# A change to a kernel

A Trainium2 kernel in raw Bass. Each change is traced through the code before it is run; then its result is given, and at the end why.

## The inputs

From the reference program:

~~~python
D_MODEL = 1024
BATCH = 1
SEQ = 256
DEPTH = 2
DEC_BATCH = 8
DEC_SEQ = 16
PAST_LEN = 128
CHUNK = 64
Q_BLOCK = 128
N_EVEN = (DEPTH + 1) // 2
N_ODD = DEPTH // 2
FOX_HEADS = 8
FOX_HD = 64
RET_HEADS = 4
RET_DK = 64
RET_DV = 128
ROPE_BASE = 10000.0
CONV_W = 31
CONV_CH = D_MODEL
N_GROUPS = 4
EXP_PER_GROUP = 8
TOP_K = 2
D_EXPERT = 256
EPS = 1e-6
FOX_W = FOX_HEADS * FOX_HD
RET_QK_W = RET_HEADS * RET_DK
RET_V_W = RET_HEADS * RET_DV
MIX_IN = 3 * FOX_W + FOX_HEADS + 2 * RET_QK_W + 2 * RET_V_W
MIX_OUT = FOX_W + RET_V_W
kernel_name = "hybrid_stream_encoder_step"
F32 = jnp.float32
_drawn_inputs = setup_inputs
def setup_inputs(seed: int = 0) -> dict:
    key = jax.random.key(seed)
    ks = list(jax.random.split(key, 32))
    def nrm(i, shape, scale):
        return scale * jax.random.normal(ks[i], shape, F32)
    return {
        'x_prompt': nrm(0, (BATCH, SEQ, D_MODEL), 1.0),
        'x_sample': nrm(1, (DEC_BATCH, DEC_SEQ, D_MODEL), 1.0),
        'cache_fox_k': nrm(2, (N_EVEN, DEC_BATCH, PAST_LEN, FOX_HEADS, FOX_HD), 1.0),
        'cache_fox_v': nrm(3, (N_EVEN, DEC_BATCH, PAST_LEN, FOX_HEADS, FOX_HD), 1.0),
        'cache_fox_logf': jax.nn.log_sigmoid(2.0 + nrm(4, (N_EVEN, DEC_BATCH, PAST_LEN, FOX_HEADS), 1.0)),
        'state_ret': nrm(5, (N_EVEN, DEC_BATCH, RET_HEADS, RET_DK, RET_DV), 0.5),
        'cache_conv': nrm(6, (N_ODD, DEC_BATCH, CONV_W - 1, CONV_CH), 0.5),
        'norm_mix': 1.0 + nrm(7, (DEPTH, D_MODEL), 0.02),
        'norm_ffn': 1.0 + nrm(8, (DEPTH, D_MODEL), 0.02),
        'w_in_mix': nrm(9, (N_EVEN, D_MODEL, MIX_IN), D_MODEL ** -0.5),
        'b_forget': 2.0 + nrm(10, (N_EVEN, FOX_HEADS), 0.5),
        'fox_q_gain': 1.0 + nrm(11, (N_EVEN, FOX_HD), 0.02),
        'fox_k_gain': 1.0 + nrm(12, (N_EVEN, FOX_HD), 0.02),
        'ret_gn_gain': 1.0 + nrm(13, (N_EVEN, RET_V_W), 0.02),
        'w_out_mix': nrm(14, (N_EVEN, MIX_OUT, D_MODEL), MIX_OUT ** -0.5),
        'w_pw1': nrm(15, (N_ODD, D_MODEL, 2 * CONV_CH), D_MODEL ** -0.5),
        'b_pw1': nrm(16, (N_ODD, 2 * CONV_CH), 0.02),
        'w_dw': nrm(17, (N_ODD, CONV_W, CONV_CH), CONV_W ** -0.5),
        'b_dw': nrm(18, (N_ODD, CONV_CH), 0.02),
        'conv_ln_g': 1.0 + nrm(19, (N_ODD, CONV_CH), 0.02),
        'conv_ln_b': nrm(20, (N_ODD, CONV_CH), 0.02),
        'w_pw2': nrm(21, (N_ODD, CONV_CH, D_MODEL), CONV_CH ** -0.5),
        'w_router_group': nrm(22, (DEPTH, D_MODEL, N_GROUPS), D_MODEL ** -0.5),
        'b_router_group': nrm(23, (DEPTH, N_GROUPS), 0.01),
        'w_router_expert': nrm(24, (DEPTH, D_MODEL, N_GROUPS * EXP_PER_GROUP), D_MODEL ** -0.5),
        'b_router_expert': nrm(25, (DEPTH, N_GROUPS * EXP_PER_GROUP), 0.01),
        'w_exp_gate': nrm(26, (DEPTH, N_GROUPS, EXP_PER_GROUP, D_MODEL, D_EXPERT), D_MODEL ** -0.5),
        'w_exp_up': nrm(27, (DEPTH, N_GROUPS, EXP_PER_GROUP, D_MODEL, D_EXPERT), D_MODEL ** -0.5),
        'w_exp_down': nrm(28, (DEPTH, N_GROUPS, EXP_PER_GROUP, D_EXPERT, D_MODEL), D_EXPERT ** -0.5),
    }
def setup_inputs(seed=0):
    import zlib
    import numpy as np
    out = dict(_drawn_inputs(seed))
    spreads = {}
    factors = {'fox_q_gain': 3.047, 'fox_k_gain': 3.114, 'conv_ln_b': 4.158}
    for name, (base, spread) in spreads.items():
        noise = np.random.default_rng([zlib.crc32(name.encode()), seed]).standard_normal(out[name].shape)
        drawn = base * np.exp(spread * noise) if base else spread * noise
        out[name] = __import__('jax').numpy.asarray(drawn.astype(out[name].dtype))
    for name, factor in factors.items():
        out[name] = (out[name] * factor).astype(out[name].dtype)
    return out
~~~

## The kernel

This version passes the check below. Parts that the changes do not touch are left out, as marked.

~~~python
import itertools
from contextlib import ExitStack
import numpy as np
import concourse.bass as bass
from concourse import mybir
F32 = mybir.dt.float32
F32R = mybir.dt.float32r
I32 = mybir.dt.int32
ALU = mybir.AluOpType
ACT = mybir.ActivationFunctionType
AXX = mybir.AxisListType.X
P = 128
D = 1024
KD = D // P
NT = 3
TOK = NT * P
SEQ, NS, LS, PAST = 256, 8, 16, 128
FH, FD = 8, 64
RH, RK, RV = 4, 64, 128
# ... lines 20 to 29 left out
NP = NE // 2
MAXWIN = TOK // CAP
EPS = 1e-6
STATE_STORES = 2
CONV_STORES = 2
NEG = -1e30
NBLK = TOK // LS
PBLK = SEQ // LS
STRIP = 32
NSTRIP = P // STRIP
ROUNDS = (3, 3, 2, 3, 2, 3, 3, 4)
PE_TAPS = [r * NSTRIP for r in ROUNDS]
UNIT = 2048
LO, HI, SLOTS = 6, 12, 18
RINGS = ((17, 6, 7, 8, 16, 9, 15, 14, 13, 12, 10, 11, 0, 1, 2, 3, 4, 5), (6, 7, 8, 9, 10, 11, 12, 13, 14, 15, 16, 17, 0, 1, 2, 3, 4, 5))
LOADS = 6 * NE // 2
HALF = LOADS // 2
NEEDED = [q for p in range(HALF // 6 - 1) for q in list(range(6 * p, 6 * p + 4)) + ([6 * p - 2, 6 * p - 1] if p else [])]
NEEDED += [HALF + n for n in (-8, -7, -6, -5, -4, -3, -2, -1)]
def place(q):
    return q % HALF % SLOTS
# ... lines 51 to 57 stand in the diff
DVE_MIXED = ("ff_abs", "lf_ready", "kd_ready", "qd_ready", "mixr_ready")
def gammas():
    return 1.0 - 2.0 ** (-5.0 - np.arange(RH, dtype=np.float64))
def layout(parts):
    at, n = {}, 0
    for name, width in parts:
        at[name] = (n, n + width)
        n += width
    return at, n
CONSTS, CONST_W = layout([
    ("ident", P), ("tri", P), ("strict", P), ("ones", P), ("blk", P), ("mask", 2 * P), ("smask", TOK), ("suffix", P), ("cos", NT * 32), ("sin", NT * 32), ("iota", 2 * CAP), ("wins", MAXWIN - 1), ("tie", EPG),
    ("onesd", P), ("eps", 1), ("strip", STRIP), ("tid", NT)])
RCONSTS, RCONST_W = layout([
    ("dec_p", RH * P), ("dec_s", RH * P), ("kdec_p", RH), ("kdec_s", 2 * RH), ("qdec_p", RH * P),
    ("qdec_s", RH * P)])
SMALL, SMALL_W = layout([("gains", 4 * KD), ("wr", 2 * KD * NR), ("br", 2 * NR), ("smt", 40), ("wdt", KD * CONV_W), ("gq", 1)])
MIXC, MIXC_W = layout([("clf", NS * FH), ("wf", KD * STRIP), ("gk", FD), ("bf", FH)])
ORDER = (6, 7, 8, 9, 0, 1, 2, 3, 4, 5, 10, 11)
ITEMS = 2 * FH
N_IN = MIX // UCOL
N_A = N_IN + 2 + 4
# ... lines 79 to 84 left out
def constants():
# ... lines 86 to 113 left out
    put("eps", np.full((P, 1), EPS))
    put("tid", np.stack([p + P * t - EMPTY for t in range(NT)], 1))
# ... lines 116 to 128 left out
    half = (p // RK)[:, None, None]
    putr("qdec_s", np.where(par[None, None, :] == half, np.stack([gg ** (idx + 1.0) for gg in g], 0)[None], 0.0))
# ... lines 131 to 152 left out
def build(nc, a, o):
    with ExitStack() as ctx:
        sems = {}
        def S(name):
            if name not in sems:
                sems[name] = ctx.enter_context(nc.semaphore(name))
            return sems[name]
# ... lines 160 to 169 left out
        X = keep("X", [P, NT, D])
# ... lines 171 to 187 left out
        C = {n: cst[:, x0:x1] for n, (x0, x1) in CONSTS.items()}
# ... lines 189 to 255 left out
        Y = under_m("Y", [P, 2, D])
# ... lines 257 to 269 left out
        IDX = rm("IDX", [P, NP, 2], I32)
# ... lines 271 to 274 left out
        YB = [[slot[at + t][:, :].rearrange("p (c n) -> p c n", c=2) for t in range(NT)] for at in (6, 6)]
# ... lines 276 to 293 left out
        PS = nc.alloc_psum_tensor("PS", [P, 8, 512], F32)
        experts = a["experts"]
        rows = [nc.dram_tensor(f"rows{lay}", [TOK, D], F32, kind="Internal").ap() for lay in range(2)]
        outs = [nc.dram_tensor(f"outs{lay}", [2 * TOK, D], F32, kind="Internal").ap() for lay in range(2)]
# ... lines 298 to 310 left out
        def _(sp):
# ... lines 312 to 314 left out
            for t in range(NT):
                sp.dma_start(X[:, t, :], a["x_tok"][:, t, :]).then_inc(S(f"tile_moved{t}"), 16)
# ... lines 317 to 319 left out
            for i in range(1, N_A):
# ... lines 321 to 325 left out
                elif i < N_IN + 2:
# ... lines 327 to 332 left out
            def expert_load(lay, q, half=0):
                sp.dma_start(slot[RINGS[lay][place(q)]][:, :], experts[bass.ds(half * HALF + (lay * LOADS + q), 1), :, :].rearrange("o p n -> p (o n)")).then_inc(
# ... lines 335 to 340 left out
            def outs_back(lay, u):
                sp.wait_ge(S("scattered"), u * SENT + SENT)
                for t in range(NT):
                    sp.dma_start(YB[lay][t], outs[lay].rearrange("(c t p) n -> t p c n", c=2, p=P)[t]).then_inc(
                        S(f"tile_moved{t}"), 16)
            def expert_loads(lay, extra0):
# ... lines 347 to 352 left out
                with sp.Fori(1, n * 2 + 2) as half:
                    for q in NEEDED:
                        freed(b + half * (NP // 2), q - SLOTS if q >= SLOTS else q + SLOTS * (laps(q) - 1) - HALF)
                        expert_load(lay, q, half % 2)
# ... lines 357 to 383 left out
            for i in range(12):
                if i < 4:
                    sp.wait_ge(S("gu_done"), b1 * 4 - 11 + i)
                elif i < LO:
# ... lines 388 to 397 left out
                if i == LO - 1:
# ... lines 399 to 402 left out
                    sp.wait_ge(S("x_done"), NT)
# ... lines 404 to 417 left out
            for t in range(NT):
                sp.wait_ge(S("x_done"), NT + t + 1)
                sp.dma_start(o["y"][:, t, :], X[:, t, :]).then_inc(S(f"tile_moved{t}"), 16)
# ... lines 421 to 423 left out
        def _(pool):
# ... lines 425 to 436 left out
            nc.gpsimd.memset(Z, 0.0).then_inc(S("pool_set"), 1)
            pool.wait_ge(S("pool_set"), 1)
            for lay in range(2):
                for t in range(2 * NT):
                    store(outs[lay][P * t:P * (t + 1), :], Z, "zeroed")
            dve_mixed(pool, "kd_ready")
            pool.wait_ge(S("ret_tr"), NT)
            nc.gpsimd.memset(QT[FD:FD + 1, :, :], 1.0).then_inc(S("pool_set"), 1)
# ... lines 445 to 451 left out
            pool.dma_start(KT[FD:FD + 1, :, :], CR[0:FH, :]).then_inc(S("kt_row"), 16)
            pool.wait_ge(S("y_done"), RH)
            pool.wait_ge(S("stored"), 16 * STATE_STORES)
            pool.dma_start(KTC[0:FD, :, :, :], a["k_past"]).then_inc(S("kc_in"), 16)
            pool.dma_start(KTC[FD:FD + 1, :, :, :].rearrange("o h b n -> o (h b) n"),
                           CT[0:NS * FH, :]).then_inc(S("kc_in"), 16)
            pool.wait_ge(S("k_ready"), NT)
            store(o["fox_k_prompt"][0].rearrange(tiles, p=P), pj(EVERY, slice(0, 2), KO, VO), "mix_stored")
            store(o["fox_k_sample"][0].rearrange(flat), pj(EVERY, 2, KO, VO), "mix_stored")
            pool.wait_ge(S("pj_ready"), 28)
            store(o["fox_v_prompt"][0].rearrange(tiles, p=P), pj(EVERY, slice(0, 2), VO, RQO), "mix_stored")
            pool.wait_ge(S("pj_ready"), 36)
            store(o["fox_v_sample"][0].rearrange(flat), pj(EVERY, 2, VO, RQO), "mix_stored")
            store(o["conv_kept"], a["cache_conv"][0, :, LS:HIST, :], "mix_stored")
            def reached(name, n):
                pool.wait_ge(S(name), n)
                pool.sem_inc(S("pool_step"), 1)
            def gather(lay, b, u, p):
                past(pool, "rows_tr", b * 2 + (2 * lay + (2 * (p - 1) if p >= 2 else 0)))
                reached("idx_read", u * UNITS + (lay + 1 + (p + 1 if p >= 2 else 0)))
# ... lines 472 to 481 stand in the diff
                    pool.wait_ge(S("x_mixed"), 2 * NT * lay + 2 * t + 2)
                    pool.dma_start(rows[lay][P * t:P * (t + 1), :], X[:, t, :]).then_inc(S("rows_in"), 16)
                pool.wait_ge(S("rows_in"), 16 * NT * (lay + 1))
                b0, u0 = layer_base(lay, extra0)
# ... lines 486 to 491 stand in the diff
                    b, u = b0 + w * NP, u0 + w
                    for p in range(NP):
                        if p < NP - 1:
# ... lines 495 to 502 stand in the diff
            store(o["conv_prompt"], U[:, :, PBLK - 1, LS:LS + HIST])
            pool.wait_ge(S("unew_ready"), KD)
            store(o["conv_new"], UN[:, :, :])
            moe(1, extra0)
            pool.wait_ge(S("stored"), 16 * (STATE_STORES + CONV_STORES))
            pool.wait_ge(S("mix_stored"), 16 * 7)
        @block.tensor
        def _(pe):
            mm = nc.tensor.matmul
            def full(seg, i):
                before = N_A // LO if seg == "c" else 0
                first = 1 if i % LO == 0 else 0
                pe.wait_ge(S(f"full{i % LO}"), 16 * (before + i // LO + 1 - first))
            pieces = iter(enumerate(PIECES))
            def in_bank(n):
                return (6, 7, 0, 1)[n] if n < 4 else 6 + n % 2
            def dense_in(m):
                for n, (pos, t) in itertools.islice(pieces, m):
                    w = dense(pos)
                    if t == 0 and n:
# ... lines 523 to 531 left out
            def filler(bank, times, tile, cols):
                for _ in range(times):
                    mm(PS[:, bank, 0:cols], tile[:, 0:P], tile[:, 0:cols], start=True, stop=True, skip_group_check=True)
# ... lines 535 to 538 left out
            for half in range(2):
                for j in range(4):
                    k = 4 * half + j
                    last = mm(PS[STRIP * j:STRIP * (j + 1), 5, 0:TOK], WF[:, k, :], HT[:, k, :], start=half == 0,
                              stop=half == 1, skip_group_check=True, tile_position=(0, STRIP * j))
# ... lines 544 to 559 left out
            def ret_scores(h):
# ... lines 561 to 568 left out
                for t in range(NT):
                    tt = slice(P * t, P * (t + 1))
                    last = mm(PS[:, h % 2, tt], QRT[0:RK, RH + h, tt], QRT[0:RK, h, tt], start=True, stop=True)
# ... lines 572 to 578 left out
            def ret_out(h):
# ... lines 580 to 589 left out
                bank = 4 + h % 2
                mm(PS[:, bank, 0:P], SD[:, h % 2, 0:P], v[0], start=True, stop=True)
                mm(PS[:, bank, P:2 * P], SD[:, h % 2, P:2 * P], v[1], start=True, stop=False)
                mm(PS[:, bank, P:2 * P], QD1[0:RK, h, :], S1[0:RK, h, 0, :], start=False, stop=True)
                out = PS[:, bank, 2 * P:3 * P]
# ... lines 595 to 716 left out
            def fox_mixed_transposes(t):
# ... lines 718 to 720 left out
                elif t == 1:
# ... lines 722 to 724 left out
                bank = 7 if t < 2 else 2
                for k in range(4):
                    last = nc.tensor.transpose(PS[:, bank, P * k:P * (k + 1)], pj(EVERY, t, QO + P * k, QO + P * (k + 1)), ident)
                last.then_inc(S("mf_tr"), 1)
            def ret_projected(n):
# ... lines 730 to 732 left out
                elif n in (2, 3):
                    pe.wait_ge(S("r_added"), n)
                elif n == 4:
                    pe.wait_ge(S("mf_ready"), 2)
                elif n == 5:
# ... lines 738 to 746 left out
            def out_half(seg, first, lhs, lay, t, h, parts=None):
# ... lines 748 to 750 left out
                elif lay == 0 and i < 2:
                    pe.wait_ge(S("r_added"), 5 + i)
                elif lay == 0:
# ... lines 754 to 773 left out
            pe.wait_ge(S("pool_set"), 2)
            scores(0)
            for i in range(ITEMS + 1):
# ... lines 777 to 786 left out
                elif i == 7:
                    ret_mixed_transposes(0)
                elif i == 8:
                    ret_mixed_transposes(1)
                    ret_mixed_transposes(2)
                elif i == 9:
                    ret_projected(0)
                elif i == 10:
                    ret_projected(1)
                elif i in (11, 12):
                    fox_mixed_transposes(i - 11)
                    ret_projected(i - 9)
                elif i in (13, 14):
                    ret_projected(i - 9)
                elif i >= 15:
                    fox_projected(0, i - 15)
            def project_out(lay, half):
                def token_transposes(t, h):
                    pe.wait_ge(S("x_mixed"), 2 * NT * lay + 2 * t + h + 1)
                    pe.wait_ge(S("hm_dve" if h else "hm_act"), NT * lay + t)
                    for k in range(4 * h, 4 * h + 4):
                        last = nc.tensor.transpose(PS[:, 4 + h, P * (k % 4):P * (k % 4 + 1)], X[:, t, P * k:P * (k + 1)], ident)
# ... lines 809 to 825 left out
                if lay:
                    half(0, 0)
                    half(0, 1)
                half(1, 0)
# ... lines 830 to 833 left out
                half(1, 1)
# ... lines 835 to 841 left out
                half(2, 0)
# ... lines 843 to 845 left out
                half(2, 1)
# ... lines 847 to 852 left out
            def moe(lay, extra0):
                def first_rows(ts):
                    for k in range(KD):
                        for t in ts:
                            last = mm(PS[:, k // 4, P * (k % 4):P * (k % 4 + 1)], X[:, t, P * k:P * (k + 1)],
# ... lines 858 to 869 left out
                def looked_up(b, u, p, unit, cols):
# ... lines 871 to 875 left out
                    elif unit == 0:
                        pe.wait_ge(S("gates_ready"), lay + 1)
                    elif unit == NP:
                        pe.wait_ge(S("gt_ready"), u + 1)
                    past(pe, "idx_read", u * UNITS + (lay + (1 + max(unit - 1, 0) if unit >= 0 else 0)))
                    for t in range(NT):
                        for e in range(2):
                            last = mm(PS[CAP * e:CAP * (e + 1), 6 + unit % 2, 0:n], G[:, p % 2, 2 * t + e, :],
                                      TB[:, t, 2 * (p % NP) + e, cols], start=t == 0, stop=t == NT - 1, skip_group_check=True)
                    last.then_inc(S("idx_done"), 1)
                def rows_transposed(b, u, p):
                    pe.wait_ge(S("xg_ready"), b * 2 + (2 * lay + 2 * p))
                    if p % 2:
                        pe.wait_ge(S("gathered1"), u * (8 * NP) + 16 * (lay + p // 2 + 1))
                    else:
                        pe.wait_ge(S("gathered0"), u * (8 * NP) + 16 * (p // 2))
                    for k in range(KD):
                        last = nc.tensor.transpose(PS[:, k // 4, P * (k % 4):P * (k % 4 + 1)], XGT[:, p % 2, P * k:P * (k + 1)],
                                                   ident)
                        if k % 4 == 3:
                            last.then_inc(S("rows_tr"), 1)
                def full_unit(u, q):
                    n = laps(q)
                    pe.wait_ge(S(f"ex_full{place(q)}"),
                               u * (16 * 2 * n) + 16 * (n * (q // HALF) + q % HALF // SLOTS + 1))
# ... lines 901 to 908 stand in the diff
                            pe.wait_ge(S("xg_ready"), b * 2 + (2 * lay + 2 * p + k // 4 + 1))
                        if k % 2 == 0:
                            full_unit(u, q)
                        w = slot[RINGS[lay][place(q)]][:, :].rearrange("p (k e n) -> p k e n", k=2, e=2)
                        for e in range(2):
                            last = mm(PS[CAP * e:CAP * (e + 1), 2 + p % 2, :], XG[:, p % 2, k, CAP * e:CAP * (e + 1)],
                                      w[:, k % 2, e, :], start=k == 0, stop=k == KD - 1, skip_group_check=True)
                        if k % 2:
                            last.then_inc(S("gu_done"), 1)
                def hidden_transposed(b, p):
                    pe.wait_ge(S("hid_ready"), b + (p + 1))
                    for j in range(2):
                        last = nc.tensor.transpose(PS[:, 2 + p % 2, P * j:P * (j + 1)], HT2[:, p % 2, P * j:P * (j + 1)],
                                                   ident)
                    last.then_inc(S("hid_tr"), 1)
                def down(b, u, p):
                    pe.wait_ge(S("hidT_ready"), b + (p + 1))
                    if p:
                        pe.wait_ge(S("y_ready"), b + p)
                    for j in range(2):
                        q = 6 * p + 4 + j
                        full_unit(u, q)
                        w = slot[RINGS[lay][place(q)]][:, :].rearrange("p (e n) -> p e n", e=2)
                        for n in range(2):
                            for e in range(2):
                                last = mm(PS[CAP * e:CAP * (e + 1), 4 + n, :], HID[:, p % 2, j, e, :],
                                          w[:, e, 512 * n:512 * (n + 1)], start=j == 0, stop=j == 1,
                                          skip_group_check=True)
                    last.then_inc(S("d_done"), 1)
                comb_bank = (6, 2, 4)
                def slots_transposed(u):
                    pe.wait_ge(S("idx_read"), u * UNITS + (lay + NP))
                    for t in range(NT):
                        last = nc.tensor.transpose(PS[:, 6, P * t:P * (t + 1)],
# ... lines 943 to 950 stand in the diff
                               start=True, stop=True).then_inc(S("comb_done"), 1)
                def x_transposes(ts, ks):
                    for k in ks:
                        for t in ts:
                            last = nc.tensor.transpose(PS[:, k, P * t:P * (t + 1)], X[:, t, P * k:P * (k + 1)], ident)
                        if 2 in ts:
                            last.then_inc(S("tr_done"), 1)
                def x_transposed(after):
                    pe.wait_ge(S("x_done"), after)
                    if after < NT:
                        x_transposes((after - 1,), range(6))
                    else:
                        x_transposes((2,), range(6))
                        x_transposes((0, 1, 2), (6, 7))
                b0, u0 = layer_base(lay, extra0)
                pe.wait_ge(S("g_ready"), b0 + (2 * lay + 1))
                first_rows((2,))
                looked_up(b0, u0, 1, -1, slice(1, 3))
                pe.wait_ge(S("steps_known"), lay + 1)
                n = pe.value_load(NW[0:1, lay:lay + 1], min_val=0, max_val=MAXWIN - 1)
                with pe.Fori(0, n + 1) as w:
                    b, u = b0 + w * NP, u0 + w
                    for p in range(NP):
                        if p == NP - 1:
                            down(b, u, p - 1)
                        gate_up(b, u, p, 0)
                        if p == 0:
                            looked_up(b, u, 0, 0, slice(0, 4))
                            looked_up(b, u, 1, 1, slice(0, 4, 3))
                        gate_up(b, u, p, 1)
                        if p + 1 < NP:
                            rows_transposed(b, u, p + 1)
                        looked_up(b, u, p + 2, p + 2, slice(0, 4) if p + 2 < NP else slice(1, 3))
                        if p == NP - 3:
                            slots_transposed(u)
                        if 1 <= p < NP - 1:
                            down(b, u, p - 1)
# ... lines 988 to 994 stand in the diff
                pe.wait_ge(S("gathered1"), (u0 + n) * (8 * NP) + (8 * NP + 16 * (lay + 1)))
                if lay == 0:
                    x_transposed(NT)
                return n
            extra0 = moe(0, 0)
            pe.wait_ge(S("dn_ready"), 1)
            for t in range(NT):
                last = mm(PS[:, t, TOK:TOK + P], C["ones"], DN[:, t, :], start=True, stop=True)
            last.then_inc(S("rb_done"), 1)
            def glu_half(c, g):
                m, cc = divmod(c, 2)
                if cc == 0:
                    full("c", 2 * m + g)
                if c >= 2 and g == 0:
                    pe.wait_ge(S("u_ready"), c - 1)
                w = dense(2 * m + g)
                for k in range(KD):
                    if c == g == 0:
                        pe.wait_ge(S("hc_ready"), k + 1)
                    last = mm(PS[:, 2 * (c % 2) + g, 0:TOK], w[:, k, P * cc:P * (cc + 1)], HC[:, k, :],
# ... lines 1015 to 1017 left out
            def taps(c):
# ... lines 1019 to 1022 left out
                elif c:
# ... lines 1024 to 1076 left out
        def _(act):
            q = InOrder(act, S("act_step"))
            A = nc.scalar.activation
            def preload(func):
                q.settle()
                q.link(A(stat[:, 13:14], C["eps"], func))
            def square(n, t, dst):
                q.do(A(dst, X[:, t, :], ACT.Square, accum_out=norms[:, n, t:t + 1]))
            def rms(n, t0, t1):
                q.settle()
                q.link(A(norms[:, n, 3 + t0:3 + t1], norms[:, n, t0:t1], ACT.Sqrt, scale=1.0 / D,
                         bias=C["eps"] if n else stat[:, 14:15]), S("rms_ready"))
# ... lines 1089 to 1145 left out
            q.link(A(SM[:, 0:12], SM[:, 0:12], ACT.Sqrt, scale=1.0 / RV, bias=C["eps"]), S("act_mixed"))
# ... lines 1147 to 1152 left out
            q.link(A(stat[:, 12:13], C["eps"], ACT.Copy), S("act_mixed"))
            evacuate(2)
            act.wait_ge(S("qk_sumsq"), 1)
            q.link(A(MS[:, :], MS[:, :], ACT.Sqrt, scale=1.0 / FD, bias=C["eps"]), S("qk_rms"))
# ... lines 1157 to 1164 left out
            q.link(A(MS[:, :], MS[:, :], ACT.Sqrt, scale=1.0 / FD, bias=C["eps"]), S("qk_rms"))
# ... lines 1166 to 1184 left out
            def fox_mixed(t):
                act.wait_ge(S("mf_tr"), t + 1)
                bank = 7 if t < 2 else 2
                q.do(A(HT[:, 0:4, P * t:P * (t + 1)], PS[:, bank, :].rearrange("p (k n) -> p k n", n=P), ACT.Copy),
# ... lines 1189 to 1213 left out
            def moe(lay, extra0):
# ... lines 1215 to 1228 left out
                act.wait_ge(S("rstd_ready"), (NT + 1) * (lay + 1))
                q.do(A(TB[:, :, :, 2], bc(norms[:, gain, 6:9], 2, NE), ACT.Copy))
                q.settle()
                q.link(A(stat[:, 12:13], C["eps"], ACT.Copy), S("tb_ready"))
                preload(ACT.Exp)
                act.wait_ge(S("gl_centred"), 2 * lay + 1)
                q.link(A(E4[:, :, :], E4[:, :, :], ACT.Exp), S("gl_exp"))
                act.wait_ge(S("gl_centred"), 2 * lay + 2)
                q.link(A(R8[:, 21:24], R8[:, 18:21], ACT.Exp), S("gl_exp"))
                preload(ACT.Silu)
                def silu(b, u, p):
                    act.wait_ge(S("gu_done"), b * 4 + (4 * p + 4))
                    act.wait_ge(S("idx_read"), u * UNITS + (lay + 2 + p))
                    if p:
                        act.wait_ge(S("hid_ready"), b + p)
                    A(SG[:, :], PS[:, 2 + p % 2, 0:FE], ACT.Silu, scale=SC[:, p, 0:1]).then_inc(S("silu_ready"), 1)
                def hidden_out(b, p):
                    act.wait_ge(S("hid_tr"), b + (p + 1))
                    A(HID[:, p % 2, :, :, :].rearrange("p j e n -> p (j e n)"), PS[:, 2 + p % 2, 0:FE], ACT.Copy
                      ).then_inc(S("hidT_ready"), 1)
# ... lines 1249 to 1256 stand in the diff
                act.wait_ge(S("steps_known"), lay + 1)
                n = act.value_load(NW[0:1, lay:lay + 1], min_val=0, max_val=MAXWIN - 1)
                with act.Fori(0, n + 1) as w:
                    b, u = b0 + w * NP, u0 + w
                    for p in range(NP):
                        if p == NP - 1:
                            y_out(b, u, p - 1)
                        silu(b, u, p)
                        if 1 <= p < NP - 1:
                            y_out(b, u, p - 1)
                        hidden_out(b, p)
                    y_out(b, u, NP - 1)
                    act.wait_ge(S("scattered"), u * SENT + SENT)
                return n
            extra0 = moe(0, 0)
            preload(ACT.Sqrt)
            for t in range(NT):
                act.wait_ge(S("x_done"), t + 1)
                square(2, t, SQC[:, t, :])
            rms(2, 0, NT)
# ... lines 1277 to 1289 left out
            for c in range(KD):
# ... lines 1291 to 1294 left out
                q.link(A(stat[:, 12:13], C["eps"], ACT.Copy), S("uhist_ready"))
# ... lines 1296 to 1302 left out
                for half in range(2):
                    q.do(A(RS[:, c % 2, 2 * half:2 * half + 2, :], PS[:, 4 + 2 * half:6 + 2 * half, 0:TOK], ACT.Copy))
                q.settle()
                q.link(A(stat[:, 12:13], C["eps"], ACT.Copy), S("strips_out"))
                if c + 2 == KD:
                    sigmoids(c + 1)
                elif c + 2 < KD:
# ... lines 1310 to 1318 left out
            for cols in (slice(0, P), slice(P, TOK)):
                q.do(A(VR[:, cols], PS[:, 1, cols], ACT.Sqrt, bias=C["eps"]), S("cstd_ready"))
# ... lines 1321 to 1330 left out
        def _(dve):
            q = InOrder(dve, S("dve_step"))
            V = nc.vector
            def tt(out, in0, in1, op, sem=None):
                q.link(V.tensor_tensor(out, in0, in1, op), sem)
# ... lines 1336 to 1353 left out
            for lay in range(2):
                tt(WR[:, lay, :, :], WR[:, lay, :, :], bc(GC[:, 2 * lay + 1, :], 2, NR), ALU.mult, S("wr_ready"))
# ... lines 1356 to 1358 left out
            tt(FF[:, :, :], FF[:, :, :], bc(BF[:, :], 1, NT), ALU.add)
# ... lines 1360 to 1363 left out
            def rotate(t):
# ... lines 1365 to 1372 left out
                q.link(V.tensor_tensor(RT[:, t, :, RK // 2:RK], T1[:, t], T2[:, t], ALU.add))
# ... lines 1374 to 1378 left out
            tt(LF[:, :, :], FF[:, :, :], LT[:, :, :], ALU.subtract, S("dve_mixed"))
            dve.wait_ge(S("ret_in"), 16)
            for t in range(2):
                tt(KDP[:, t], RT[:, t, RH:2 * RH, :], bc(RC["kdec_p"], 2, RK), ALU.mult)
            for par in range(2):
                tt(KDS[:, :, par, :], RT[:, 2, RH:2 * RH, :],
# ... lines 1385 to 1391 left out
            tt(QD1[0:RK], QRT[0:RK, 0:RH, P:2 * P], RC["qdec_p"][0:RK].rearrange("p (h n) -> p h n", h=RH), ALU.mult)
            act_mixed(dve, "qd2_in")
            tt(QD2[:, :, :], QD2[:, :, :], RC["qdec_s"].rearrange("p (h n) -> p h n", h=RH), ALU.mult, S("dve_mixed"))
            gam = gammas()
            def decay(h):
# ... lines 1397 to 1406 left out
                q.link(V.scalar_tensor_tensor(S1[0:RK, h, 1, :], S1[0:RK, h, 0, :], float(gam[h] ** P),
                                              PS[0:RK, 2 + h % 2, P:2 * P], ALU.mult, ALU.add), S("s2_ready"))
            def centre(h):
# ... lines 1410 to 1412 left out
                tt(YR[:, :, h, :], YR[:, :, h, :], bc(mean, 2, RV), ALU.subtract, S("yr_centred"))
# ... lines 1414 to 1421 left out
            for j in range(4):
                for h in range(RH):
                    q.do(V.scalar_tensor_tensor(STN[:, j, h, :], STt[:, j, h, :], float(gam[h] ** LS),
                                                PS[:, j, RV * h:RV * (h + 1)], ALU.mult, ALU.add),
# ... lines 1426 to 1429 left out
            for t in range(NT):
                tt(YR[:, t, :, :], YR[:, t, :, :], bc(SM[:, RH * t:RH * (t + 1)], 2, RV), ALU.mult)
            def head_norms(c0, i):
                for t in range(NT):
                    dve.wait_ge(S("pj_ready"), 16 + 6 * i + t)
                    src, sq = pj(EVERY, t, c0, c0 + FH * FD), pj(EVERY, t, RGO, MIX)
                    tt(sq, src, src, ALU.mult)
                    red(MS[:, FH * t:FH * (t + 1)], sq.rearrange("p (h d) -> p h d", d=FD), ALU.add,
# ... lines 1438 to 1440 left out
                for t in range(NT):
                    v = pj(EVERY, t, c0, c0 + FH * FD).rearrange("p (h d) -> p h d", d=FD)
                    tt(v, v, bc(MS[:, FH * t:FH * (t + 1)], 2, FD), ALU.mult, None if i else S("q_ready"))
                    if i:
                        tt(v, v, bc(GK[:, :], 1, FH), ALU.mult, S("k_ready"))
            head_norms(QO, 0)
            for t in range(NT):
# ... lines 1448 to 1450 left out
                if t == 0:
                    dve.wait_ge(S("gn_in"), 16)
                    tt(pj(EVERY, EVERY, RQO, RVO), pj(EVERY, EVERY, RQO, RVO), bc(GN[:, :], 1, NT), ALU.mult)
# ... lines 1454 to 1459 left out
            def mask(i):
# ... lines 1461 to 1464 left out
                if i < FH:
                    q.do(V.scalar_tensor_tensor(SS[:, i % 2, 0:P], PS[:, i % 2, 0:P], CQ[:, 0, h:h + 1],
                                                C["mask"][:, P:2 * P], ALU.add, ALU.add))
                    q.link(V.scalar_tensor_tensor(SS[:, i % 2, P:3 * P], PS[:, i % 2, P:3 * P], CQ[:, 1, h:h + 1],
                                                  C["mask"], ALU.add, ALU.add))
# ... lines 1470 to 1472 left out
                else:
                    q.link(V.scalar_tensor_tensor(SS[:, i % 2, :], PS[:, i % 2, 0:TOK], CQ[:, 2, h:h + 1], C["smask"],
                                                  ALU.add, ALU.add))
# ... lines 1476 to 1490 left out
            def add_ret(n):
                t, h = divmod(n, 2)
                dve.wait_ge(S("ret_done"), n + 1)
                v = X[:, t, 512 * h:512 * (h + 1)]
                q.link(V.tensor_tensor(v, v, PS[:, RET_BANK[n], :], ALU.add), S("r_added"))
            def add_half(lay, i):
                t, h = divmod(i, 2)
                dve.wait_ge(S("out_done"), 2 * NT * lay + i + 1)
                v = X[:, t, 512 * h:512 * (h + 1)]
                q.do(V.tensor_tensor(v, v, PS[:, RING[i % 4], :], ALU.add), S("x_mixed"))
            act_mixed(dve, "csum_read")
            mask(0)
            for i in range(ITEMS + 1):
# ... lines 1504 to 1507 left out
                if i == 6:
                    act_mixed(dve, "rg_silu")
                    tt(pj(EVERY, EVERY, RGO, MIX), pj(EVERY, EVERY, RGO, MIX), pj(EVERY, EVERY, RQO, RVO), ALU.mult, S("dve_mixed"))
                elif 9 <= i < 15:
# ... lines 1512 to 1519 left out
            def logits_out(lay, t):
                gain = 2 * lay + 1
                dve.wait_ge(S("logits_done"), NT * lay + t + 1)
                q.do(V.scalar_tensor_tensor(LG[:, t, :], PS[:, 2 + t % 2, 0:NR], norms[:, gain, 6 + t:7 + t],
                                            BR[:, lay, :], ALU.mult, ALU.add), S("lg_ready"))
            def of_tiles(name, t0, t1):
                return R8[:, name + t0:name + t1]
            def group_chosen(t0, t1):
# ... lines 1528 to 1538 left out
                for t in ts_:
                    q.do(V.scalar_tensor_tensor(SE[:, t, :].rearrange("p (g e) -> p g e", g=NG),
                                                bc(FAR[:, t, :], 2, EPG), NEG,
                                                LG[:, t, NG:NR].rearrange("p (g e) -> p g e", g=NG), ALU.add, ALU.add))
                q.settle()
            def first_max(onehot, best, t0, t1):
# ... lines 1545 to 1551 left out
                tt(onehot[:, t0:t1, :], onehot[:, t0:t1, :], bc(of_tiles(3, t0, t1), 2, NE), ALU.is_equal)
            def second_chosen(t0, t1):
                q.link(V.scalar_tensor_tensor(SE[:, t0:t1, :], O1[:, t0:t1, :], 2 * NEG, SE[:, t0:t1, :], ALU.mult, ALU.add))
                first_max(O2, 15, t0, t1)
                tt(SE[:, t0:t1, :], O1[:, t0:t1, :], O2[:, t0:t1, :], ALU.add, S("chosen"))
            def steps_of(lay, t0, t1):
                dve.wait_ge(S("ranks_done"), 2 * lay + (1 if t0 == 0 else 2))
                q.link(V.scalar_tensor_tensor(SL[:, t0:t1, :], PS[:, 7, NE * t0:NE * t1].rearrange("p (t n) -> p t n", n=NE),
                                              1.0, SE[:, t0:t1, :], ALU.add, ALU.mult))
                q.link(V.tensor_scalar(SV[:, :, :].rearrange("p q (t e) -> p q t e", e=2)[:, :, t0:t1, :],
                                       SL[:, t0:t1, :].rearrange("p t (q e) -> p q t e", e=2), -1.0, None, ALU.add))
# ... lines 1563 to 1567 left out
            def add_projection(lay):
# ... lines 1569 to 1596 left out
                q.link(V.scalar_tensor_tensor(TB[:, :, :, 0], O2[:, :, :], float(TOK), bc(C["tid"], 2, NE), ALU.mult, ALU.add),
                       S("code_ready"))
                first_onehots(1, 0, 3, S("g_ready"))
                tt(E4[:, :, :], LG[:, :, 0:NG], bc(R8[:, 0:3], 2, NG), ALU.subtract, S("gl_centred"))
                tt(R8[:, 18:21], R8[:, 15:18], R8[:, 12:15], ALU.subtract, S("gl_centred"))
            add_projection(0)
            def moe(lay, extra0):
                gain = 2 * lay + 1
                def onehot(u, p):
                    dve.wait_ge(S("idx_done"), u * UNITS + (lay + p))
                    V.tensor_tensor(G[:, p % 2, :, :], bc(ranks_of(p), 1, NT * 2), bc(SV[:, p % NP, :], 2, CAP),
                                    ALU.is_equal).then_inc(S("g_ready"), 1)
                def index_out(u, p, unit, kinds, cols):
                    dve.wait_ge(S("idx_done"), u * UNITS + (lay + unit + 2))
                    n = len(range(2)[cols])
                    V.tensor_scalar(IDX[:, p % NP, kinds], PS[:, 6 + unit % 2, 0:n], float(EMPTY), None, ALU.add)
                    V.tensor_copy(SC[:, p % NP, cols], PS[:, 6 + unit % 2, n:2 * n]).then_inc(S("idx_read"), 1)
# ... lines 1614 to 1623 left out
                        dve.wait_ge(S("rows_tr"), b * 2 + (2 * lay + 2 * p + h + 1))
                        V.tensor_tensor(XG[:, p % 2, 4 * h:4 * h + 4, :], PS[:, h, :].rearrange("p (k n) -> p k n", n=P),
                                        bc(GC[:, gain, 4 * h:4 * h + 4], 2, P), ALU.mult).then_inc(S("xg_ready"), 1)
                def gates():
                    dve.wait_ge(S("gl_exp"), 2 * lay + 1)
                    red(R8[:, 6:9], E4[:, :, :], ALU.add)
                    q.link(V.reciprocal(R8[:, 9:12], R8[:, 6:9]))
                    dve.wait_ge(S("gl_exp"), 2 * lay + 2)
                    ts(R8[:, 24:27], R8[:, 21:24], 1.0, None, ALU.add)
                    q.link(V.reciprocal(R8[:, 24:27], R8[:, 24:27]))
                    tt(R8[:, 27:30], R8[:, 24:27], R8[:, 9:12], ALU.mult)
                    tt(R8[:, 30:33], R8[:, 27:30], R8[:, 21:24], ALU.mult)
                    tt(O1[:, :, :], O1[:, :, :], bc(R8[:, 27:30], 2, NE), ALU.mult)
                    tt(O2[:, :, :], O2[:, :, :], bc(R8[:, 30:33], 2, NE), ALU.mult)
                    tt(TB[:, :, :, 3], O1[:, :, :], O2[:, :, :], ALU.add, S("gates_ready"))
                def extra_windows():
                    dve.wait_ge(S("counts_done"), lay + 1)
                    q.link(V.tensor_reduce(out=R8[:, 33:34], in_=PS[:, 5, 0:NE], axis=AXX, op=ALU.max))
                    ts(R8[:, 34:39], C["wins"], R8[:, 33:34], None, ALU.is_lt)
                    red(R8[:, 39:40], R8[:, 34:39], ALU.add)
                    ts(NW[:, lay:lay + 1], R8[:, 39:40], 1.0, None, ALU.mult, sem=S("steps_known"))
# ... lines 1645 to 1651 stand in the diff
                with dve.Fori(0, n + 1) as w:
                    b, u = b0 + w * NP, u0 + w
                    index_out(u, 0, 0, slice(0, 2), slice(0, 2))
                    index_out(u, 1, 1, slice(0, 1), slice(1, 2))
                    onehot(u, 2)
                    for p in range(NP):
                        hidden(b, p)
                        if p + 1 < NP:
                            rows_out(b, p + 1)
                        if p + 2 < NP:
                            index_out(u, p + 2, p + 2, slice(0, 2), slice(0, 2))
                        else:
                            index_out(u, p + 2, p + 2, slice(1, 2), slice(0, 1))
                        if p == NP - 3:
                            dve.wait_ge(S("gt_tr"), u + 1)
                            V.tensor_copy(GT[:, :], PS[:, 6, 0:TOK]).then_inc(S("gt_ready"), 1)
                            V.tensor_scalar(SV[:, :, :], SV[:, :, :], float(-CAP), None, ALU.add).then_inc(S("sv_moved"), 1)
                            dve.wait_ge(S("sv_moved"), u + 1)
# ... lines 1670 to 1686 stand in the diff
            for t in range(NT):
                q.do(V.tensor_scalar(DN[:, t, :], ident, norms[:, 2, 6 + t:7 + t], None, ALU.mult),
                     S("dn_ready") if t == NT - 1 else None)
            q.do(V.memset(U[:, :, 0, 0:HIST], 0.0))
            q.link(V.memset(U[:, :, 1, 0:HIST - LS], 0.0))
            dve.wait_ge(S("rb_ready"), 1)
            for k in range(KD):
                dve.wait_ge(S("tr_done"), k + 1)
                q.do(V.scalar_tensor_tensor(HC[:, k, :], PS[:, k, 0:TOK], GC[:, 2, k:k + 1], RB[:, :], ALU.mult,
                                            ALU.mult), S("hc_ready"))
            def blocks(x):
                return x.rearrange("p (b l) -> p b l", l=LS)
            def gated(c):
                dve.wait_ge(S("sig_ready"), c + 1)
                q.do(V.scalar_tensor_tensor(U[:, c, :, HIST:], blocks(PS[:, 2 * (c % 2), 0:TOK]), SMT[:, c:c + 1],
                                            blocks(SGC[:, c % 2, :]), ALU.add, ALU.mult), S("u_ready"))
            def diagonals(c):
                if c >= 2:
                    dve.wait_ge(S("taps_done"), c - 1)
                q.do(V.tensor_tensor(DG[:, c % 2, 0:PE_TAPS[c], :], bc(C["strip"], 1, PE_TAPS[c]),
                                     bc(WDT[:, c, 0:PE_TAPS[c]], 2, STRIP), ALU.mult), S("diag_ready"))
            def folded(c):
# ... lines 1709 to 1714 left out
                q.do(V.tensor_tensor(YC[:, c, :], YC[:, c, :], part, ALU.add), S("y_conv"))
            diagonals(0)
            for c in range(KD):
# ... lines 1718 to 1724 left out
                for w in range(PE_TAPS[c], CONV_W):
# ... lines 1726 to 1732 left out
                    if n == 0:
                        ins = V.tensor_scalar(acc, src, tap, SMT[:, 16 + c:17 + c], ALU.mult, ALU.add)
                    elif n == 1:
                        ins = V.tensor_scalar(acc, src, tap, None, ALU.mult)
                    else:
                        ins = V.scalar_tensor_tensor(acc, src, tap, acc, ALU.mult, ALU.add)
                    q.do(ins, side)
                q.settle()
                q.link(V.tensor_tensor(YC[:, c, :], YC[:, c, :], YD[:, :], ALU.add), S("conv_sum"))
# ... lines 1742 to 1817 left out
~~~

## The check

Each version is built for the chip and then run in the instruction-level simulator with its race detector on. The run must end, and the outputs must be finite and agree with the reference within bounds. A version can fail by a data race, a semaphore race, a deadlock, NaN or inf, wrong values, a read of memory that it has not written, or a refusal by the build. The simulator fills memory that was never written with NaN and refuses most reads of bytes that still belong to an earlier tile.

## Change 1, to the kernel above

~~~diff
--- before.py
+++ after.py
@@ -51,7 +51,7 @@
 def laps(q):
     return len(range(place(q), HALF, SLOTS))
 UNITS = NP + 2
-SENT = 16 * (NP - 1)
+SENT = 16 * NP
 EMPTY = 1024
 UCOL = 256
 ACT_MIXED = ("ft_ready", "ff_in", "ff_ln", "qd2_in", "yr_rms", "csum_read", "rg_silu")
@@ -472,10 +472,12 @@
                 pool.indirect_dma_start(XGT[:, p % 2, :], None, rows[lay], bass.IndirectOffsetOnAxis(IDX[:, p % NP, 1:2], 0),
                                         bounds_check=TOK - 1, oob_is_err=False).then_inc(S(f"gathered{p % 2}"), 16)
             def scatter(lay, b, u, p):
-                if p:
-                    pool.wait_ge(S("scattered"), u * SENT + 16 * p)
+                pool.wait_ge(S("scattered"), u * SENT + 16 * (p + 1))
                 reached("y_ready", b + (p + 1))
                 pool.indirect_dma_start(outs[lay], bass.IndirectOffsetOnAxis(IDX[:, p, 0:1], 0), Y[:, p % 2, :], None,
+                                        bounds_check=2 * TOK - 1, oob_is_err=False).then_inc(S("scattered"), 16)
+            def scatter_last(lay):
+                pool.indirect_dma_start(outs[lay], bass.IndirectOffsetOnAxis(IDX[:, NP - 1, 0:1], 0), Y[:, 1, :], None,
                                         bounds_check=2 * TOK - 1, oob_is_err=False).then_inc(S("scattered"), 16)
             def moe(lay, extra0):
                 for t in range(NT):
@@ -486,6 +488,8 @@
                 if lay == 0:
                     pool.wait_ge(S("zeroed"), 16 * 4 * NT)
                 gather(lay, b0, u0, 1)
+                nc.gpsimd.memset(Y[:, 1, :], 0.0).then_inc(S("pool_set"), 1)
+                pool.wait_ge(S("pool_set"), 3 + lay)
                 pool.wait_ge(S("steps_known"), lay + 1)
                 n = pool.value_load(NW[0:1, lay:lay + 1], min_val=0, max_val=MAXWIN - 1)
                 with pool.Fori(0, n + 1) as w:
@@ -495,8 +499,11 @@
                             gather(lay, b, u, p + 2)
                         if p >= 1:
                             scatter(lay, b, u, p - 1)
+                        else:
+                            scatter_last(lay)
                         if p == NP - 1:
                             gather(lay, b, u, p + 2)
+                    reached("y_ready", b + NP)
                 return n
             extra0 = moe(0, 0)
             pool.wait_ge(S("uhist_ready"), KD)
@@ -901,8 +908,6 @@
                 def gate_up(b, u, p, half):
                     if p >= 2 and half == 0:
                         pe.wait_ge(S("hidT_ready"), b + (p - 1))
-                    elif p == 0 and half == 0:
-                        pe.wait_ge(S("comb_added"), u * (2 * NT) + (lay + 1))
                     for k in range(4 * half, 4 * half + 4):
                         q = 6 * p + k // 2
                         if k % 4 == 0:
@@ -943,8 +948,8 @@
                                                    G[:, 1, 2 * t:2 * t + 2, :].rearrange("p e c -> p (e c)"), ident)
                     last.then_inc(S("gt_tr"), 1)
                 def combined(b, u):
-                    pe.wait_ge(S("y_ready"), b + NP)
-                    pe.wait_ge(S("idx_read"), u * UNITS + (lay + 1 + UNITS))
+                    pe.wait_ge(S("y_ready"), b)
+                    pe.wait_ge(S("idx_read"), u * UNITS + (lay + 1))
                     for t in range(NT):
                         for h in range(2):
                             mm(PS[:, comb_bank[t] + h, :], GT[:, P * t:P * (t + 1)], Y[:, 1, 512 * h:512 * (h + 1)],
@@ -988,7 +993,7 @@
                         hidden_transposed(b, p)
                     down(b, u, NP - 1)
                     rows_transposed(b, u, NP)
-                    combined(b, u)
+                combined(b0 + (n * NP + NP), u0 + (n + 1))
                 if lay == 0:
                     x_transposed(1)
                     x_transposed(2)
@@ -1249,8 +1254,8 @@
                 def y_out(b, u, p):
                     act.wait_ge(S("d_done"), b + (p + 1))
                     act.wait_ge(S("idx_read"), u * UNITS + (lay + 2 + p))
-                    if p >= 2:
-                        act.wait_ge(S("scattered"), u * SENT + 16 * (p - 1))
+                    if p:
+                        act.wait_ge(S("scattered"), u * SENT + 16 * p)
                     A(Y[:, p % 2, :], PS[:, 4:6, :].rearrange("p a n -> p (a n)"), ACT.Copy,
                       scale=SC[:, p, 1:2]).then_inc(S("y_ready"), 1)
                 b0, u0 = layer_base(lay, extra0)
@@ -1645,7 +1650,7 @@
                 b0, u0 = layer_base(lay, extra0)
                 extra_windows()
                 rows_out(b0, 0)
-                dve.sem_inc(S("comb_added"), 1)
+                V.tensor_scalar(IDX[:, NP - 1, 0:1], C["eps"], 0.0, float(EMPTY), ALU.mult, ALU.add)
                 index_out(u0, 1, -1, slice(1, 2), slice(0, 1))
                 gates()
                 n = dve.value_load(NW[0:1, lay:lay + 1], min_val=0, max_val=MAXWIN - 1)
@@ -1670,17 +1675,20 @@
                         if p + 1 < NP:
                             onehot(u, p + 3)
                     rows_out(b, NP)
-                    dve.wait_ge(S("comb_added"), u * (2 * NT) + (lay + 1))
-                    for t in range(NT):
-                        for h in range(2):
-                            dve.wait_ge(S("comb_done"), u * (2 * NT) + (2 * t + h + 1))
-                            v = X[:, t, 512 * h:512 * (h + 1)]
-                            V.tensor_tensor(v, v, PS[:, (6, 2, 4)[t] + h, :], ALU.add).then_inc(S("comb_added"), 1)
-                dve.wait_ge(S("comb_added"), (u0 + n) * (2 * NT) + (lay + 1 + 2 * NT))
-                for t in range(NT):
+                def add_back(t):
                     dve.wait_ge(S(f"tile_moved{t}"), 16 * (lay + 2))
                     for c in range(2):
-                        tt(X[:, t, :], X[:, t, :], YB[lay][t][:, c, :], ALU.add, S("x_done") if c else None)
+                        tt(X[:, t, :], X[:, t, :], YB[lay][t][:, c, :], ALU.add)
+                def add_last(t):
+                    dve.wait_ge(S("comb_done"), 2 * NT * lay + 2 * t + 2)
+                    bank, v = (6, 2, 4)[t], X[:, t, :].rearrange("p (h n) -> p h n", h=2)
+                    tt(v, v, PS[:, bank:bank + 2, :], ALU.add, S("x_done"))
+                add_back(0)
+                add_back(1)
+                add_last(0)
+                add_last(1)
+                add_back(2)
+                add_last(2)
                 return n
             extra0 = moe(0, 0)
             rstd(2, 0, NT, NT + 2)
~~~

### Trace

**1. Hunks in order.**
- `SENT` goes from 16·(NP−1) to 16·NP (semaphore `scattered`).
- `scatter` now waits at every p for `u * SENT + 16 * (p + 1)`. The new `scatter_last` reads `IDX[:, NP - 1, 0:1]` and `Y[:, 1, :]`, writes `outs[lay]` and adds 16 to `scattered`.
- The pool zeroes `Y[:, 1, :]` before its window loop, with waits on `pool_set` 3 + lay.
- The pool loop calls `scatter_last` at p = 0 and ends each window with `reached("y_ready", b + NP)`.
- `gate_up` loses its `comb_added` wait.
- `combined` has its two waits rebased and moves out of the PE window loop. It writes PSUM banks 6, 7, 2, 3, 4, 5.
- `y_out` waits on `scattered` for p ≥ 1.
- DVE replaces its `comb_added` increment with a write of `IDX[:, NP - 1, 0:1]`.
- DVE drops the per-window add of `PS` into X. After the loop it runs `add_back` and `add_last`, and `x_done` moves to `add_last`.

**2. `scattered`, counted with NE = 32, so NP = 16 and SENT = 256.** A window u issues `scatter_last` at p = 0 and `scatter(0)` to `scatter(14)` at p = 1..15, which is 16 transfers or 256.
- `scatter(0)` waits u·256+16, which is `scatter_last` landed. `scatter(14)` waits u·256+240, which is `scatter_last` and scatters 0..13. Each wait names exactly the earlier transfers.
- `y_out(1)` waits +16, so the transfer out of `Y[:, 1]` is over. `y_out(2)` waits +32, so `scatter(0)` has released `Y[:, 0]`. `y_out(15)` waits +240, so `scatter(13)` has released `Y[:, 1]`.
- ACT closes each window with `u * SENT + SENT`, and `outs_back` uses the same form. Both equal the issued total.

**3. Can the next window's `scatter_last` be in flight beside `scatter(14)`, letting a mix of increments meet +256?** The pool's `reached("y_ready", b + NP)` alone does not prevent it, since `y_out(15)` waits only +240. Before `scatter_last`, however, the pool runs `gather(lay, b, u, 2)`, which needs `idx_read` at u·18+lay+4, that is unit 2 of the new window. DVE emits unit 2 after `hidden(b, 0)`, whose body is left out. If that body waits for the new `silu(b, 0)`, as the ACT/DVE hand-off through `SG` suggests, ACT has by then passed its wait for the full 256. On the printed lines no fault is established here.

**4. `scatter_last` in the first window.** `IDX[:, 15, 0:1]` must be defined. DVE writes eps·0.0 + 1024 from `C["eps"]`, [P,1] into [P,1] int32, an SBUF operand with two immediates. The index 1024 exceeds `bounds_check=2 * TOK - 1` = 767, and `oob_is_err=False`, so nothing lands.
- The write has no increment of its own. The following `index_out` increments `idx_read` from a later DVE instruction, and the pool's gather waits on that. VectorE is a strict FIFO.
- `Y[:, 1]` is written by the pool memset and waited for through `pool_set`: Z gives 1, QT gives 2, and this one gives 3, then 4 for lay 1. Lines 445 to 451 are left out.
- Which older buffers lie under `Y` is also left out, so the earlier memset's region cannot be checked.

**5. Is `IDX[:, 15, 0]` overwritten under a running `scatter_last`?** `index_out(u, 15, 15, ...)` runs at p = 13. `y_out(1)` waits for `scatter_last`, and `silu(b, 3)` follows `y_out(1)` on ACT. DVE's `hidden(b, 13)` comes well after that, subject to the left-out body of `hidden`.

**6. Waits lost with the moved `combined`.** In the old loop it waited for `y_ready` b+NP before the next window. Does `down(b, u, 0)`, which has no `y_ready` wait, overwrite banks 4 and 5 while `y_out(15)` reads them? It waits `hidT_ready` b+1, which comes from `hidden_out(b, 0)`. On ACT that instruction follows the previous window's `y_out(15)`, and ACT is a strict FIFO. Closed.
Bank 2 for `gate_up(b, u, 0, 0)`: the previous `down(b, u, 15)` waited `hidT_ready` through pair 15. Closed. Bank 6 for unit 0: `past(pe, "idx_read", u * UNITS + (lay + 1 ...))` covers every unit of the previous window. Closed.

**7. `combined` after the loop.** With n = 0 in layer 0 its arguments are b = 16, u = 1. The waits are `y_ready` ≥ 16 and `idx_read` ≥ 19, which is 1 + 18 units, and both are reachable. It issues six matmuls, one `comb_done` each: t = 0 into banks 6, 7; t = 1 into 2, 3; t = 2 into 4, 5.
`add_last(t)` waits 6·lay + 2t + 2: 2, 4, 6, then 8, 10, 12. The counts agree. Its operands are [P, 2, 512] on both sides, with one tensor input from PSUM.

**8. Who may overwrite those six banks before DVE has read them?** In layer 0 PE goes on directly to:

`x_transposed(1)`, which is `pe.wait_ge(S("x_done"), after)` and then `x_transposes((after - 1,), range(6))`.

For after = 1 this transposes X tile 0 into `PS[:, k, 0:128]` for k = 0..5. Banks 2 to 5 are among them.
The new DVE order is `add_back(0)`, `add_back(1)`, `add_last(0)`, `add_last(1)`, `add_back(2)`, `add_last(2)`. The first `x_done` comes from `add_last(0)`, which has read only banks 6 and 7.
At `x_done` = 1, banks 2, 3 still hold the product for tile 1, unread until `add_last(1)`. Banks 4, 5 hold the product for tile 2, unread until `add_last(2)`, which also follows `add_back(2)` and its wait on `tile_moved2`.

**9. Is there another wait on PE that holds those transposes?** Between `combined(...)` and the transposes stands only the `gathered1` wait, which concerns the pool's gathers, and then `if lay == 0: x_transposed(1)`. Position check: the diff's context prints `combined(...)`, `if lay == 0:`, `x_transposed(1)`, `x_transposed(2)`; the `gathered1` wait follows these and does not precede them, so even that is not in between. No PE line waits for `add_last(1)` or `add_last(2)` before `x_done` reaches 2 or 3.
In the old version `x_done` came after `dve.wait_ge(S("comb_added"), ... + 2 * NT)`, so every bank had been read first. That ordering went with the removed block.

**10. What follows.** On `x_done` = 1, PE writes bank 2, columns 0..127, while `add_last(1)` reads all of banks 2 and 3 over 1024 fp32 elements per partition. PE then writes bank 4 with `add_last(2)` still to come. Nothing orders either pair. The Trainium skill's PSUM page says a TensorE write and a VectorE read of the same bank and quadrant at once collide, even at disjoint columns; here the columns also overlap. Tile 1's and tile 2's sums would also take transposed X as data.

**11. Remaining places.** Layer 1 runs no `x_transposed`, so its tail is clean. SP's `x_done` ≥ NT still implies all `YB` reads, because `add_back(2)` precedes `add_last(2)`. Stores of `y` wait NT+t+1, with tile t final by then.

**12. Weighing.** The scatter counts, the deferred pair 15 and the index placeholder hold on the printed lines. The fault is at the end of layer 0: `x_done` is now signalled tile by tile while PE's transposes use banks 2 to 5, which hold products not yet read. It is met on every run, as layer 0 always reaches it. The race detector should report TensorE's transpose write against VectorE's `add_last` read before wrong values reach the comparison.

Verdict before the run: it fails with a data race (chance of passing: 3 in 100).

### Result

The version failed with a data race.

~~~text
PsumBankConflict: PSUM bank conflict (core 0): DVE READ(PS) and the earlier PE WRITE(PS) both use PSUM bank 2, partitions 0-31, and nothing orders them: the earlier instruction is PE instruction #1555 and engine DVE is only synchronized with PE instructions through #1550.
Prior Instruction I-4534 :  PE Matmult out=[dt.float32@PS_set+1024:[[4096, 128], [1, 128]]] in=[dt.float32@cst_50_set:[[1905, 128], [1, 128]], dt.float32@X_49_set+256:[[3072, 128], [1, 128]]] start_tensor_calc=True stop_tensor_calc=True is_transpose=True tile_size=(128, 128) tile_position=(0, 0) 
Current Instruction I-8948 : DVE TensorTensor wait:S[comb_done]>=4 out=[dt.float32@X_49_set+1024:[[3072, 128], [1, 1024]]] in=[dt.float32@X_49_set+1024:[[3072, 128], [1, 1024]], dt.float32@PS_set+1024:[[4096, 128], [1, 1024]]] op=AluOpType.add  update:S[x_done]++1
~~~

## Trying a fix

Steps 8 to 10 found it: PE #1555 is the X-tile-0 transpose into bank 2, released by `add_last(0)`, while I-8948 is `add_last(1)`. A repair must read banks 2 to 5 before any `x_done`; ordering DVE also finishes PE's `Y` reads before ACT reacts.

~~~diff
--- before.py
+++ after.py
@@ -1679,15 +1679,13 @@
                     dve.wait_ge(S(f"tile_moved{t}"), 16 * (lay + 2))
                     for c in range(2):
-                        tt(X[:, t, :], X[:, t, :], YB[lay][t][:, c, :], ALU.add)
+                        tt(X[:, t, :], X[:, t, :], YB[lay][t][:, c, :], ALU.add, S("x_done") if c else None)
                 def add_last(t):
                     dve.wait_ge(S("comb_done"), 2 * NT * lay + 2 * t + 2)
                     bank, v = (6, 2, 4)[t], X[:, t, :].rearrange("p (h n) -> p h n", h=2)
-                    tt(v, v, PS[:, bank:bank + 2, :], ALU.add, S("x_done"))
-                add_back(0)
-                add_back(1)
-                add_last(0)
-                add_last(1)
-                add_back(2)
-                add_last(2)
+                    tt(v, v, PS[:, bank:bank + 2, :], ALU.add)
+                for t in range(NT):
+                    add_last(t)
+                for t in range(NT):
+                    add_back(t)
                 return n
             extra0 = moe(0, 0)
~~~

All three product reads now precede the first `x_done` on DVE, so PE's transposes follow them. Each layer still gives three increments, each after its tile's last addition and `YB` reads. `comb_done` does not depend on `tile_moved`, so no new cycle appears. The single `combined` after the loop and the deferred scatter stay. The remaining risk is a later fault in layer 1 or in left-out lines, which the first message may have hidden. Chance of passing: 86 in 100.

The patched version passed the check.

The run confirms that the race is gone with `combined` outside the loop; the patched version was not run on a chip. The patch cures the fault but adds more order than needed. "A repair must read banks 2 to 5 before any `x_done`" is too strong, since PE could wait longer instead. Given up are, among others, the early `add_back(0)` and `add_back(1)`, and tile 0's transposes into banks 0 and 1 beside the product reads.

## Why change 1 failed

When a semaphore is the only thing that lets another engine write PSUM, it has to be raised after the last read of every bank and quadrant that the writer touches at that count; otherwise the writer needs a further wait that orders it after those reads. `add_last(0)` raised it after reading banks 6 and 7 only, while its waiter writes `range(6)`. The passing kernel was protected by `dve.wait_ge(S("comb_added"), ...)` over all six adds, ahead of any `x_done`. On a chip, besides the collision that step 10 cites, unread sums can be overwritten.

The trace in hindsight. The verdict before the run was right, and for the real cause; steps 8 to 10 decided it. Step 9 first says "stands only the `gathered1` wait"; no wait stands between `combined` and `x_transposed(1)`, as that step itself then corrects. The counts of steps 2 and 7 hold when recounted.

Steps 3 and 5 rested on the left-out body of `hidden`, and step 4 left open what lies under `Y`. The patched version keeps those lines, so the simulator accepts them; that settles nothing for the chip.

To carry over. When a tile-by-tile semaphore replaces one raised after all PSUM reads, list the banks its waiter writes at each count and check that every one has been read by then, or that another wait holds the write until it has.
